# A change to a kernel

A Trainium2 kernel in raw Bass. Each change is traced through the code before it is run; then its result is given, and at the end why.

## The inputs

From the reference program:

~~~python
D_MODEL = 1024
BATCH = 1
SEQ = 1024
DEPTH = 2
N_META = 16
BLOCK_Q = 128
PAD = BLOCK_Q - N_META
HG_WIDTH = D_MODEL // 2
HG_HEADS = 4
HG_DK = HG_WIDTH // HG_HEADS
HG_DV = HG_WIDTH // HG_HEADS
HG_CHUNK = 64
DA_WIDTH = D_MODEL // 4
DA_HEADS = 4
DA_DV = DA_WIDTH // DA_HEADS
DA_DQK = DA_DV // 2
FX_WIDTH = D_MODEL // 4
FX_HEADS = 4
FX_DH = FX_WIDTH // FX_HEADS
MIX_WIDTH = HG_WIDTH + DA_WIDTH + FX_WIDTH
IN_SIZES = (HG_WIDTH, HG_WIDTH, HG_WIDTH, HG_WIDTH,
            DA_WIDTH, DA_WIDTH, DA_WIDTH,
            FX_WIDTH, FX_WIDTH, FX_WIDTH, FX_HEADS)
IN_WIDTH = sum(IN_SIZES)
N_GROUPS = 4
EXPERTS_PER_GROUP = 8
N_EXPERTS = N_GROUPS * EXPERTS_PER_GROUP
TOP_K = 2
D_EXPERT = D_MODEL // 2
MOE_BLOCK = 128
ROPE_THETA = 10000.0
EPS = 1e-6
NEG = -1e30
TINY = 1e-30
kernel_name = "hymba_hgrn2_diff_fox_hmoe"
_drawn_inputs = setup_inputs
def setup_inputs(seed: int = 0) -> dict:
    key = jax.random.key(seed)
    ks = jax.random.split(key, 20)
    nrm = jax.random.normal
    f32 = jnp.float32
    return {
        "x": nrm(ks[0], (BATCH, SEQ, D_MODEL), f32),
        "meta_tokens": nrm(ks[1], (N_META, D_MODEL), f32),
        "norm_mix": 1.0 + 0.02 * nrm(ks[2], (DEPTH, D_MODEL), f32),
        "w_in": nrm(ks[3], (DEPTH, D_MODEL, IN_WIDTH), f32) * D_MODEL ** -0.5,
        "hgrn_lb": 0.5 * nrm(ks[4], (DEPTH, HG_WIDTH), f32),
        "hgrn_norm": 1.0 + 0.02 * nrm(ks[5], (DEPTH, HG_DV), f32),
        "diff_lambda": 0.1 * nrm(ks[6], (DEPTH, 4, DA_DQK), f32),
        "diff_norm": 1.0 + 0.02 * nrm(ks[7], (DEPTH, DA_DV), f32),
        "fox_bias": 3.0 + 0.1 * nrm(ks[8], (DEPTH, FX_HEADS), f32),
        "fox_norm": 1.0 + 0.02 * nrm(ks[9], (DEPTH, FX_DH), f32),
        "w_out": nrm(ks[10], (DEPTH, MIX_WIDTH, D_MODEL), f32) * MIX_WIDTH ** -0.5,
        "norm_ffn": 1.0 + 0.02 * nrm(ks[11], (DEPTH, D_MODEL), f32),
        "w_group": nrm(ks[12], (DEPTH, D_MODEL, N_GROUPS), f32) * D_MODEL ** -0.5,
        "b_group": 0.01 * nrm(ks[13], (DEPTH, N_GROUPS), f32),
        "w_router": nrm(ks[14], (DEPTH, D_MODEL, N_EXPERTS), f32) * D_MODEL ** -0.5,
        "b_router": 0.01 * nrm(ks[15], (DEPTH, N_EXPERTS), f32),
        "w1": nrm(ks[16], (DEPTH, N_EXPERTS, D_MODEL, D_EXPERT), f32) * D_MODEL ** -0.5,
        "w3": nrm(ks[17], (DEPTH, N_EXPERTS, D_MODEL, D_EXPERT), f32) * D_MODEL ** -0.5,
        "w2": nrm(ks[18], (DEPTH, N_EXPERTS, D_EXPERT, D_MODEL), f32) * D_EXPERT ** -0.5,
        "norm_final": 1.0 + 0.02 * nrm(ks[19], (D_MODEL,), f32),
    }
def setup_inputs(seed=0):
    import zlib
    import numpy as np
    out = dict(_drawn_inputs(seed))
    spreads = {}
    factors = {'b_group': 3.755, 'b_router': 3.046, 'norm_final': 2.835}
    for name, (base, spread) in spreads.items():
        noise = np.random.default_rng([zlib.crc32(name.encode()), seed]).standard_normal(out[name].shape)
        drawn = base * np.exp(spread * noise) if base else spread * noise
        out[name] = __import__('jax').numpy.asarray(drawn.astype(out[name].dtype))
    for name, factor in factors.items():
        out[name] = (out[name] * factor).astype(out[name].dtype)
    return out
~~~

## The kernel

This version passes the check below. Parts that the changes do not touch are left out, as marked.

~~~python
import math
from contextlib import ExitStack
import numpy as np
import concourse.bass as bass
from concourse import mybir
F32 = mybir.dt.float32
I32 = mybir.dt.int32
F32R = mybir.dt.float32r
ALU = mybir.AluOpType
ACT = mybir.ActivationFunctionType
AX = mybir.AxisListType
D = 1024
SEQ = 1024
DEPTH = 2
META = 16
L = META + SEQ
P = 128
T = 1 + SEQ // P
KD = D // P
HEADS = 4
HW = 128
AW = 64
DQK = AW // 2
BAND_DA = HEADS * 4 * HW
BAND_FX = BAND_DA + HEADS * 2 * AW
BAND_V = BAND_FX + HEADS * 2 * AW
BAND_FF = BAND_V + 2 * HEADS * AW
GROUPS = 4
PER_GROUP = 8
EXPERTS = GROUPS * PER_GROUP
ROUTES = GROUPS + EXPERTS
F = D // 2
KF = F // P
EPS = 1e-6
TINY = 1e-30
NEG = -1e30
SMALL = P // 2
SPAN = P + SMALL
ROUNDS = EXPERTS
SLOTS = (ROUNDS + 2) * SPAN
assert SLOTS % P == 0 and 2 * L // (SMALL + 1) <= ROUNDS
assert (EXPERTS + (2 * L - EXPERTS) // P + 1) // 2 <= ROUNDS
LEVELS = [64, 32, 16, 8, 4, 2, 1]
NL = len(LEVELS) + 1
PHASES = 8
ONE = 1
def rows(j):
    return META if j == 0 else P
def cols(j):
    return slice(0, META) if j == 0 else slice(META + P * (j - 1), META + P * j)
def chunks(n):
    return [(a, min(a + 512, n)) for a in range(0, n, 512)]
BANK = 512
def side_of(u, j):
    return 0 if u % 2 == 0 else 3 * BANK - (META if j == T - 1 else 0)
def pieces(at, n):
    cuts = [at] + [x for x in range(512, 4096, 512) if at < x < at + n] + [at + n]
    return [(a - at, b - at) for a, b in zip(cuts, cuts[1:])]
def bundles(j):
    return [list(range(i, min(i + 4, j + 1))) for i in range(0, j + 1, 4)]
FIRST = [sum(len(bundles(i)) for i in range(j)) for j in range(T + 1)]
BUNDLES = FIRST[T]
ALL = 2 * HEADS
TILES = ALL * T
TURNS = ALL * BUNDLES
def maps_of(n):
    return 2 if n < HEADS else 1
UNITS = [(n, j, c) for n in range(ALL) for j in range(T) for c in range(maps_of(n))]
LAST = [max(u for u, (n, j, _) in enumerate(UNITS) if n * T + j == t) for t in range(TILES)]
def ahead(t):
    upto = [min(LAST[i] + 2, len(UNITS) - 1) for i in (t - 1, t) if i >= 0]
    return list(range((upto[0] if t else 1) + 1, upto[-1] + 1))
def first_turn(t):
    return t // T * BUNDLES + FIRST[t % T]
CUTS = [(0, 260), (260, 520), (520, 780), (780, L)]
PARTS = len(CUTS)
QA = [0]
QD = [0]
for n_ in range(ALL):
    QA.append(QA[-1] + (3 * PARTS if n_ < HEADS else 2 * PARTS + 1))
    QD.append(QD[-1] + PARTS)
SLOTS_OF = 6
PLAN_DA = {
    0: [["b1@6"], ["d0@2"], ["a2.0@1"], ["e0@6"], ["f0@2"], ["a2.1@1"]],
    1: [["c1@6"], [], ["a2.2@1"], ["d1@6"], [], ["e1@6", "a2.3@1"]],
    2: [["g@4"], ["f1@6"], ["b2@2"], [], [], ["c2@6"]],
    3: [["a3.0@2"], ["d2@6"], [], ["e2@6", "a3.1@2"], [], ["f2@6", "a3.2@2"]],
    4: [[], ["a3.3@2"], [], [], ["b3@6"], []],
    5: [["o@6"], ["a0.0@2+"], ["c3@6"], [], ["d3@6", "a0.1@2+"], []],
    6: [["e3@6"], ["a0.2@2+"], ["f3@6"], [], ["h@6", "a0.3@2+"], []],
    7: [[], ["b0@6+"], [], ["a1.0@6+"], [], ["a1.1@6+"]],
    8: [[], ["a1.2@6+"], [], ["a1.3@6+"], ["c0@2+"], []]}
PLAN_FX = {
    7: [[], ["a0.0@6+"], [], ["a0.1@6+"], [], ["a0.2@6+"]],
    8: [[], ["a0.3@6+"], ["a1.0@2+"], [], ["a1.1@2+"], []],
    0: [[], ["a1.2@2"], [], ["a1.3@2"], [], []],
    1: [["a2.0@6"], [], ["a2.1@6"], [], ["a2.2@6"], []],
    2: [["g@2"], [], ["a2.3@6"], [], [], ["a3.0@2"]],
    3: [[], [], ["a3.1@2"], [], [], []],
    4: [[], ["a3.2@2"], [], [], [], []],
    5: [["a3.3@2"], [], [], [], [], []],
    6: [[], [], ["o@6"], [], ["h@6"], []]}
DURING_V = [[(0, p) for p in now] for now in (
    ["a0@2"], ["b0@7"], ["a1@2"], ["c0@7"], ["d0@2", "b1@7"], ["e0@2"], ["f0@7", "a2@2"], ["c1@7"], ["d1@2", "b2@7"],
    ["e1@2"], ["f1@7", "a3@2"], ["c2@7"], ["d2@2", "b3@7"], ["e2@2"], ["f2@7", "c3@2"], ["d3@7"], ["e3@2"], ["f3@7"])]
DURING_V[15].append((1, "a0@6"))
DURING_V[17].append((1, "b0@5"))
DURING_V += [[(1, "a1@6")]]
def pieces_at(slot):
    n, at = divmod(slot, T * SLOTS_OF)
    j, s = divmod(at, SLOTS_OF)
# ... lines 112 to 114 left out
    for plan in (PLAN_DA, PLAN_FX):
        for piece in plan.get(j, [[]] * SLOTS_OF)[s]:
            target = n + 2 if piece[-1] == "+" else n + 1
            piece = piece.rstrip("+")
            if piece[0] in "ohg":
                mine = (n >= 1 or piece[0] != "g") and (plan is PLAN_DA) == (n + 1 < HEADS)
            else:
                mine = target < ALL and (plan is PLAN_DA) == (target < HEADS)
            if mine:
                out.append((n - 1 if piece[0] == "g" else n if piece[0] in "oh" else target, piece))
    return out
class Steps:
    def __init__(self, engine, semaphore, every, base=0):
        self.engine, self.semaphore, self.every, self.base = engine, semaphore, every, ONE + base
    def begin(self, turn):
        self.turn, self.n = turn, 0
        self.last = (self.semaphore, self.base + turn * self.every)
    def made(self, instruction):
        self.n += 1
        instruction.then_inc(self.semaphore, 1)
        self.last = (self.semaphore, self.base + self.turn * self.every + self.n)
    def after(self, semaphore, value):
        self.last = (semaphore, ONE + value)
    def settle(self):
        self.engine.wait_ge(*self.last)
    def end(self):
        assert self.n == self.every, (self.semaphore, self.n, self.every)
def build(nc, A, out, stop=PHASES, depth=DEPTH):
    nc.disable_value_cache = True
    with ExitStack() as ctx:
        def sb(name, shape, dt=F32):
            return ctx.enter_context(nc.sbuf_tensor(name, shape, dt))
        from_one = []
        def signal(name):
            return ctx.enter_context(nc.semaphore(name))
        def sem(name):
            from_one.append(signal(name))
            return from_one[-1]
        h = sb("h", [P, T, D])
        ident = sb("ident", [P, P])
        causal = sb("causal", [P, P])
        with nc.sbuf_tensor("gamma", [P, D], F32) as gamma:
# ... lines 157 to 185 left out
        ARENA = 41456
        with nc.sbuf_tensor("arena", [P, ARENA], F32) as arena:
            pass
        SCRATCH = KD * L + T * D
        ROUNDED = 9 * L + 2 * P + 3 * L
        below = sb("below", [P, SCRATCH])
        rounded = sb("rounded", [P, ROUNDED], F32R)
# ... lines 193 to 196 left out
            def __init__(self, at):
                self.at = at
            def take(self, *shape, parts=P):
                n = int(np.prod(shape))
                assert self.at + n <= ARENA - P, (self.at + n, ARENA)
                v = arena[0:parts, self.at:self.at + n]
                self.at += n
                if len(shape) == 2:
                    v = v.rearrange("p (a b) -> p a b", a=shape[0])
                if len(shape) == 3:
                    v = v.rearrange("p (a b c) -> p a b c", a=shape[0], b=shape[1])
                return v
        HGRN_LOADS = 2 * KD * 2 * HW + NL * P + L
# ... lines 210 to 216 left out
        QK = s.take(len(LEVELS), L)
# ... lines 218 to 224 left out
        AT = s.take(2, P)
        KtT = s.take(2, P)
        S = s.take(2, P)
# ... lines 228 to 234 left out
        def operands_of(n):
            return sets[(n + 1) % 2]
# ... lines 237 to 242 left out
        DK = rounded[:, at:at + L]
# ... lines 244 to 253 left out
        V = s.take(T, 2 * HEADS * AW)
        WT = s.take(3, 512)
# ... lines 256 to 258 left out
        SK, SQ = cos, sin
        swap = s.take(P)
        w_ff = s.take(KD, HEADS)
        fx_c = s.take(1 + 1 + HEADS)
        OT = s.take(4 * P + META)
        twice = s.take(AW)
        ah = s.take(T, AW)
        rinv_a = s.take(2, 2 * T)
        w_qk = [mix[:, 0:KD, D - 2 * P + b * P:D - P + b * P] for b in range(2)]
        def weights_in(n, j, c):
            t = n * T + j
            if n < HEADS:
                return powers[3] if c else powers[t % 3]
            return powers[(0, 3, 1, 2)[(t - HEADS * T) % 4]]
        def turned_out(j):
            if j == 0:
                return OT[0:AW, 4 * P:4 * P + META]
            return OT[:, (j - 1) % 4 * P:(j - 1) % 4 * P + P]
        def fold_of(kind):
            return {"o": range(0, 1), "h": range(1, 5), "g": range(5, T)}[kind]
# ... lines 279 to 305 left out
        E = [s.take(T, EXPERTS), s.take(T, EXPERTS)]
# ... lines 307 to 332 left out
        after = s.take(ROUNDS)
# ... lines 334 to 343 left out
        XT = s.take(KD, P)
        XS = s.take(KD, SMALL)
        sg = s.take(F)
        G = s.take(F)
        GT = s.take(KF, P)
        yb = s.take(2, D)
        assert s.at <= SCRATCH
        s = Place(SCRATCH)
        W2.append(s.take(KF, D))
        W1.append(s.take(KD, F))
        W3.append(s.take(KD, F))
        W2.append(s.take(KF, D))
        s = Place(SCRATCH + HGRN_LOADS)
        ya = s.take(2 * (T - 1), D).rearrange("p (j k) d -> p j k d", k=2)
        assert s.at + D <= ARENA - P
        ps = ctx.enter_context(nc.psum_tensor("ps", [P, 8, 512], F32))
        flat = ps[:, :, :].rearrange("p b n -> p (b n)")
        bigps = [flat[:, 0:1536], flat[:, 1536:3072]]
        xg = nc.dram_tensor("xg", (SLOTS, D), F32, kind="Internal").ap()
        decay_rows = nc.dram_tensor("decay_rows", (2, HEADS, L), F32, kind="Internal").ap()
        met, passed = signal("met"), signal("passed")
        s_start, s_par, s_x0 = signal("s_start"), signal("s_par"), signal("s_x0")
        s_init, s_initd = signal("s_init"), signal("s_initd")
        s_zero, s_zfill = signal("s_zero"), signal("s_zfill")
        s_gamma, s_clean = signal("s_gamma"), signal("s_clean")
        v_own = sem("v_own")
        n_rstd, n_u, n_tp, n_ua, n_uv, n_act = [], [], [], [], [], []
        for which in ("mixn", "ffnn", "last"):
            n_rstd.append(sem(which + "_rstd"))
            n_u.append(sem(which + "_u"))
            n_act.append(sem(which + "_act"))
            if which != "last":
                n_tp.append(sem(which + "_tp"))
                n_ua.append(sem(which + "_ua"))
                n_uv.append(sem(which + "_uv"))
        h_const, h_wfq, h_wig = signal("h_const"), signal("h_wfq"), signal("h_wig")
        h_f, h_q, h_ig, h_igc = sem("h_f"), sem("h_q"), sem("h_ig"), sem("h_igc")
        h_gexp, h_clamped, h_logf, h_diff = sem("h_gexp"), sem("h_clamped"), sem("h_logf"), sem("h_diff")
        h_decay, h_factor, h_glast = sem("h_decay"), sem("h_factor"), sem("h_glast")
        h_lvl, h_at, h_ktT, h_ktTc = sem("h_lvl"), sem("h_at"), sem("h_ktT"), sem("h_ktTc")
        h_o, h_oc, h_ds, h_S = sem("h_o"), sem("h_oc"), sem("h_ds"), sem("h_S")
        h_eg, h_ss, h_rstd, h_out = sem("h_eg"), sem("h_ss"), sem("h_rstd"), sem("h_out")
        h_v, h_a = sem("h_v"), sem("h_a")
        t_w = [signal("t_w0"), signal("t_w1")]
        t_proj, t_raw, t_perm, t_rot = sem("t_proj"), sem("t_raw"), sem("t_perm"), sem("t_rot")
        t_parts, t_rep, t_qa, t_qd = sem("t_parts"), sem("t_rep"), sem("t_qa"), sem("t_qd")
        t_dk, t_dec = sem("t_dk"), signal("t_dec")
        t_S, t_max, t_P, t_W = sem("t_S"), sem("t_max"), sem("t_P"), sem("t_W")
        t_T, t_WT, t_pv, t_oc = sem("t_T"), sem("t_WT"), sem("t_pv"), sem("t_oc")
        t_ss, t_rstd, t_out = sem("t_ss"), sem("t_rstd"), sem("t_out")
        t_row, t_ah = sem("t_row"), sem("t_ah")
        t_v, t_a = sem("t_v"), sem("t_a")
        v_w, v_t, v_p, v_c = signal("v_w"), signal("v_t"), sem("v_p"), sem("v_c")
        f_w, f_st = signal("f_w"), signal("f_st")
        f_p, f_x, f_act, f_d = (sem(n) for n in ("f_p", "f_x", "f_act", "f_d"))
        p_w = signal("p_w")
        p_tp, p_ta, p_tv, p_mm, p_h = (sem(n) for n in ("p_tp", "p_ta", "p_tv", "p_mm", "p_h"))
        r_w, r_sc, r_done = signal("r_w"), signal("r_sc"), sem("r_done")
        r_turn = sem("r_turn")
        r_lg, r_v, r_exp, r_m, r_rank, r_cnt, r_dest, r_A, r_tot = (sem(n) for n in (
            "r_lg", "r_v", "r_exp", "r_m", "r_rank", "r_cnt", "r_dest", "r_A", "r_tot"))
        m_x = [signal("m_x0"), signal("m_x1")]
        m_w13 = [signal("m_w13_0"), signal("m_w13_1")]
        m_w2 = [signal("m_w2_0"), signal("m_w2_1")]
        m_xt, m_xtc, m_h, m_e, m_v, m_g, m_gt, m_gtc, m_ya, m_yv = (sem(n) for n in (
            "m_xt", "m_xtc", "m_h", "m_e", "m_v", "m_g", "m_gt", "m_gtc", "m_ya", "m_yv"))
        m_up, m_y = [sem("m_up0"), sem("m_up1")], [sem("m_y0"), sem("m_y1")]
        m_out = [signal("m_out0"), signal("m_out1")]
        c_y = [signal(f"c_y{n}") for n in range(T // 2 + 1)]
        c_h = sem("c_h")
        s_store = signal("s_store")
        block = ctx.enter_context(nc.Block())
        ENG = 5
        def wait_alone(engine, semaphore, value):
            engine.wait_ge(semaphore, value)
            engine.sem_inc(passed, 1)
        def all_met(layer, phase):
            return layer * ((PHASES - 1) * ENG - 1) + (phase + 1) * ENG - 1
        def meet(engine, layer, phase):
            engine.sem_inc(passed, 1)
            engine.drain().then_inc(met, 1)
            wait_alone(engine, met, all_met(layer, phase))
        CLEANS = 9
        @block.sync
        def _(sp):
            def load_gamma(row):
                sp.dma_start(gamma[:, :], row.partition_broadcast(P)).then_inc(s_gamma, 16)
            sp.dma_start(ident[:, :], A["c_ident"]).then_inc(s_start, 16)
            sp.dma_start(h[0:META, 0, :], A["meta_tokens"]).then_inc(s_x0, 16)
# ... lines 433 to 445 left out
            with sp.Fori(0, depth) as layer:
                load_gamma(A["norm_mix"][layer])
                if stop > 1:
                    w = A["w_in"][layer].rearrange("(p k) c -> p k c", k=KD)
                    sp.dma_start(w_fq, w[:, :, 0:2 * HW]).then_inc(h_wfq, 16)
                    sp.dma_start(w_ig, w[:, :, 2 * HW:4 * HW]).then_inc(h_wig, 16)
                    sp.dma_start(masks, A["c_masks"]).then_inc(h_const, 16)
                    sp.dma_start(reset, A["c_reset"].partition_broadcast(P)).then_inc(h_const, 16)
                meet(sp, layer, 0)
                if stop > 1:
                    def load_qk(n):
                        b = n % 2 if n < HEADS + 2 else 1
                        at = BAND_DA + n * 2 * AW
                        w = A["w_in"][layer].rearrange("(p k) c -> p k c", k=KD)
                        sp.dma_start(w_qk[b], w[:, :, at:at + 2 * AW]).then_inc(t_w[b], 16)
                    load_qk(0)
                    load_qk(1)
                    with sp.Fori(1, HEADS) as head:
                        t = layer * HEADS + head
                        w = A["w_in"][layer].rearrange("(p k) c -> p k c", k=KD)
                        wait_alone(sp, h_q, ONE + t)
# ... lines 467 to 475 left out
                if stop > 2:
# ... lines 477 to 480 left out
                    for n in (2, 3, 4, 5):
                        wait_alone(sp, t_proj, ONE + layer * ALL * PARTS + (n - 1) * PARTS)
                        load_qk(n)
                    wait_alone(sp, f_st, layer * 32 + 32)
                    wait_alone(sp, t_dk, ONE + layer * 3 + 2)
                    for head in range(HEADS):
                        rows_of = decay_rows[0:2, head:head + 1].rearrange("a h n -> a (h n)")
                        sp.dma_start(SK[32 * head + 2:32 * head + 4], rows_of).then_inc(t_dec, 16)
                        sp.dma_start(SQ[32 * head:32 * head + 2], rows_of).then_inc(t_dec, 16)
                    wait_alone(sp, t_dk, ONE + layer * 3 + 3)
                    for n in (6, 7):
                        wait_alone(sp, t_proj, ONE + layer * ALL * PARTS + n * PARTS)
                        load_qk(n)
                    load_gamma(A["norm_ffn"][layer])
                    wait_alone(sp, t_proj, ONE + layer * ALL * PARTS + ALL * PARTS)
                    sp.dma_start(w_o, A["w_out"][layer].rearrange("(k p) c -> p k c", p=P)).then_inc(p_w, 16)
                    meet(sp, layer, 2)
                    meet(sp, layer, 3)
                if stop > 5:
                    sp.dma_start(w_r, A["w_route"][layer].rearrange("(p k) c -> p k c", k=KD)).then_inc(r_w, 16)
                    sp.dma_start(b_r, A["b_route"][layer].partition_broadcast(P)).then_inc(r_w, 16)
                    for dst, src in ((earlier, "c_earlier"), (valid, "c_valid"), (first4, "c_first4"), (first8, "c_first8"),
                                     (blk_no, "c_blk_no")):
                        sp.dma_start(dst, A[src]).then_inc(r_w, 16)
# ... lines 505 to 536 left out
        def _(act):
            nc.scalar.preload_act_table_set("natural_log_exp_and_others")
            steps = [Steps(act, n_act[0], 2 * T), Steps(act, n_act[1], 2 * T), Steps(act, n_act[2], 2 * (T - 1))]
            def norm_stats(which, turn, j, count=T, first=0):
                r, st = rows(j), steps[which]
                st.made(act.activation(junk[which][0:r], h[0:r, j, :], ACT.Square, accum_out=ss[0:r, j:j + 1]))
                st.settle()
                st.made(act.activation(lnss[0:r, j:j + 1], ss[0:r, j:j + 1], ACT.Ln, bias=eps[0:r, :],
                                       scale=1.0 / D))
                st.settle()
                act.activation(rstd[0:r, j:j + 1], lnss[0:r, j:j + 1], ACT.Exp, scale=-0.5)\
                   .then_inc(n_rstd[which], 1)
            def norm_copy(which, turn, j):
                r = rows(j)
                act.wait_ge(n_tp[which], ONE + turn * 2 * T + 2 * j + 1)
                act.activation((uT, uT2)[which][:, 0:4, cols(j)], ps[:, 2, :].rearrange("p (k n) -> p k n", k=4)[:, :, 0:r],
                               ACT.Copy).then_inc(n_ua[which], 1)
# ... lines 554 to 558 left out
            def piece_act(layer, n, piece):
# ... lines 560 to 562 left out
                x = int(piece[1])
                (lo, hi), H0 = CUTS[x], layer * ALL * PARTS
                ops, done = operands_of(n), layer * QA[ALL] + QA[n]
                if kind == "a" and n < HEADS:
                    act.wait_ge(t_proj, ONE + H0 + n * PARTS + x + 1)
                    act.wait_ge(t_parts, ONE + layer * HEADS * PARTS + n * PARTS + x)
                    act.activation(raw[:, 0:hi - lo], ps[:, bank, 0:hi - lo], ACT.Copy).then_inc(t_raw, 1)
                elif kind == "a":
                    act.wait_ge(t_proj, ONE + H0 + n * PARTS + x + 1)
                    act.activation(ops[1][AW:2 * AW, lo:hi], ps[AW:2 * AW, bank, 0:hi - lo], ACT.Copy).then_inc(t_qa, 1)
                    act.wait_ge(t_qa, ONE + done + 2 * x + 1)
                    act.activation(ops[1][0:AW, lo:hi], ops[1].bitcast(F32)[AW:2 * AW, lo:hi], ACT.Copy)\
                       .then_inc(t_qa, 1)
                else:
                    g = "cde".index(kind)
                    act.wait_ge(t_rep, ONE + layer * HEADS * 4 * PARTS + n * 4 * PARTS + 4 * x + g + 1)
                    act.activation(ops[g][:, lo:hi], ps[:, bank, 0:hi - lo], ACT.Copy).then_inc(t_qa, 1)
            def during_act(layer, at):
                for n, piece in DURING_V[at - 1] if at else []:
                    piece_act(layer, n, piece)
            def pieces_act(layer, slot):
                for n, piece in pieces_at(slot - 1):
                    piece_act(layer, n, piece)
            def decay_act(layer, n):
                act.wait_ge(t_dec, layer * 2 * HEADS * 16 + 2 * HEADS * 16)
                act.activation(operands_of(n)[3], SQ, ACT.Copy, scale=fx_c[:, 2 + n - HEADS:3 + n - HEADS])\
                   .then_inc(t_qa, 1)
            def attend_act(layer):
                U0, G0, J0 = layer * len(UNITS), layer * TURNS, layer * TILES
                def exps(u):
                    n, j, c = UNITS[u]
                    t, r, wide_, side, at = n * T + j, rows(j), META + P * j, side_of(u, j), 2 * j + c
                    act.wait_ge(t_max, ONE + U0 + u + 1)
                    if c == 0 and t >= 3:
                        act.wait_ge(t_T, ONE + G0 + first_turn(t - 2 if t <= HEADS * T else t - 3))
                    act.activation(weights_in(n, j, c)[0:r, 0:wide_], flat[0:r, side:side + wide_], ACT.Exp,
                                   bias=negmax[0:r, at:at + 1], accum_out=rowsum[0:r, at:at + 1]).then_inc(t_P, 1)
                def turned(t, b):
                    n, j = divmod(t, T)
                    g, tiles, r = first_turn(t) + b, bundles(j)[b], rows(j)
                    act.wait_ge(t_T, ONE + G0 + g + 1)
                    if g >= 3:
                        act.wait_ge(t_pv, ONE + G0 + g - 2)
                    wide_ = r if j == 0 else P * len(tiles)
                    act.activation(WT[0:r, g % 3, 0:wide_], ps[0:r, 5, 0:wide_], ACT.Copy).then_inc(t_WT, 1)
                def copy_out(t):
                    n, j = divmod(t, T)
                    at = t % 2 * P
                    act.wait_ge(t_pv, ONE + G0 + first_turn(t + 1))
                    done = (layer * ALL + n) * 3
                    if j == 0 and n:
                        act.wait_ge(t_row, ONE + done - 2)
                    if j == 1:
                        act.wait_ge(t_row, ONE + done)
                    if j == 5:
                        act.wait_ge(t_row, ONE + done + 2)
                    act.activation(turned_out(j), ps[0:P if j else AW, 7, at:at + rows(j)], ACT.Copy).then_inc(t_oc, 1)
                exps(0)
                exps(1)
                for t in range(TILES + 2):
                    n, j = divmod(t, T)
                    slot = t * SLOTS_OF
                    if j == 4 and 1 <= n < ALL:
                        head_rstd(t_ss, t_a, t_rstd, layer * ALL + n - 1, AW)
                    new = ahead(t) if t < TILES else []
                    late = new[1:] if n < HEADS and j == T - 2 else []
                    mine = 1 <= t <= TILES and (t - 1) // T < HEADS
                    parts_ = len(bundles((t - 1) % T)) if mine else 0
                    if new:
# ... lines 632 to 642 left out
                    pieces_act(layer, slot + 3)
                    if parts_ > 1:
                        turned(t - 1, 1)
                    pieces_act(layer, slot + 4)
                    if parts_ > 2:
                        turned(t - 1, 2)
                    for u in late:
                        exps(u)
                    pieces_act(layer, slot + 5)
                    if HEADS - 1 <= n < ALL - 1 and j == (6 if n < HEADS else 5):
                        decay_act(layer, n + 1)
                head_rstd(t_ss, t_a, t_rstd, layer * ALL + ALL - 1, AW)
            def head_rstd(ready, own, done, turn, width):
                act.wait_ge(ready, ONE + turn + 1)
                act.activation(lnss[:, :], ss[:, :], ACT.Ln, bias=eps[:, :], scale=1.0 / width).then_inc(own, 1)
                act.wait_ge(own, ONE + turn + 1)
                act.activation(rstd[:, :], lnss[:, :], ACT.Exp, scale=-0.5).then_inc(done, 1)
            with act.Fori(0, depth) as layer:
                act.wait_ge(s_x0, 16 * T)
# ... lines 662 to 675 left out
                        def copy_ig(j):
                            r = rows(j)
                            act.wait_ge(h_ig, ONE + t * T + j + 1)
                            if j == 0:
                                act.wait_ge(h_o, ONE + t * T)
                                act.wait_ge(h_ds, ONE + t * (T - 1))
                                act.wait_ge(h_out, ONE + t)
                            act.activation(ig[0:r, j, :], ps[0:r, 6 + j % 2, 0:2 * HW], ACT.Copy).then_inc(h_igc, 1)
# ... lines 684 to 721 left out
                    def copy_v(j):
                        act.wait_ge(v_p, ONE + layer * T + j + 1)
                        act.activation(V[0:rows(j), j, :], ps[0:rows(j), 3 + j % 2, :], ACT.Copy).then_inc(v_c, 1)
# ... lines 725 to 744 left out
                    def copy_mT(j):
                        act.wait_ge(p_tp, ONE + layer * 2 * T + 2 * j + 1)
                        act.wait_ge(p_mm, ONE + layer * T + max(j - 1, 0))
                        act.activation(mT[:, j % 2, 0:4, 0:rows(j)],
                                       ps[:, 6, :].rearrange("p (k n) -> p k n", k=4)[:, :, 0:rows(j)],
                                       ACT.Copy).then_inc(p_ta, 1)
# ... lines 751 to 833 left out
        def _(pe):
            def norm_turn(which, turn, j):
                pe.wait_ge(n_u[which], ONE + turn * T + j + 1)
                pe.wait_ge(n_ua[which], ONE + turn * T + j)
                pe.wait_ge(n_uv[which], ONE + turn * T + j)
                for k in range(KD):
                    bank = 2 if k < 4 else 5
                    mm = pe.transpose(ps[:, bank, (k % 4) * P:(k % 4 + 1) * P], mix[:, j, k * P:(k + 1) * P],
                                      ident[:, :])
                    if k % 4 == 3:
                        mm.then_inc(n_tp[which], 1)
            pe.wait_ge(s_start, 16)
            def project(dst, w, lo, hi):
                for a, b in chunks(L):
                    for k in range(KD):
                        mm = pe.matmul(dst[0:hi - lo, a:b], w[:, k, lo:hi], uT[:, k, a:b],
                                       start=(k == 0), stop=(k == KD - 1))
                return mm
            pending = {bank: [] for bank in range(8)}
            scored = {}
            def take_bank(bank):
                for semaphore, value in pending[bank]:
                    wait_alone(pe, semaphore, value)
                pending[bank] = []
            def piece_pe(layer, n, piece):
# ... lines 859 to 871 left out
                    mm.then_inc(t_row, 1)
                    pending[bank] = [(t_ah, ONE + (layer * ALL + n) * 3 + "ohg".index(kind) + 1)]
                    return
                x = int(piece[1])
                (lo, hi), ops = CUTS[x], operands_of(n)
                H0 = layer * HEADS * PARTS + n * PARTS
                out = ps[:, bank, 0:hi - lo]
                if kind == "a":
                    part = [2 * int(piece[3]), 2 * int(piece[3]) + 1] if piece[2] == "." else range(KD)
                    b = n % 2 if n < HEADS + 2 else 1
                    nth = n // 2 + 1 if n < HEADS + 2 else n - 2
                    if x == 0 and 0 in part:
                        pe.wait_ge(t_w[b], layer * (48 if b == 0 else 80) + nth * 16)
                    for k in part:
                        mm = pe.matmul(out, w_qk[b][:, k, :], uT[:, k, lo:hi], start=(k == 0), stop=(k == KD - 1),
                                       skip_group_check=True)
                    if KD - 1 not in part:
                        return
                    mm.then_inc(t_proj, 1)
                    if n < HEADS:
                        pending[bank] = [(t_raw, ONE + H0 + x + 1)]
                    else:
# ... lines 894 to 899 left out
                else:
                    g = "cdef".index(kind)
                    if g == 0:
                        pe.wait_ge(t_parts, ONE + H0 + x + 1)
                    pe.matmul(out, sel[:, 2 * g, :], xh[(n * PARTS + x) % 2][:, 0:hi - lo], start=True, stop=False)
                    pe.matmul(out, sel[:, 2 * g + 1, :], xl[(n * PARTS + x) % 2][:, 0:hi - lo], start=False, stop=True)\
                      .then_inc(t_rep, 1)
                    if kind == "f":
                        pending[bank] = [(t_qd, ONE + layer * QD[ALL] + QD[n] + x + 1)]
                    else:
                        pending[bank] = [(t_qa, ONE + layer * QA[ALL] + QA[n] + 3 * x + g + 1)]
            def during_pe(layer, at):
                for n, piece in DURING_V[at]:
                    piece_pe(layer, n, piece)
            def pieces_pe(layer, slot):
                for n, piece in pieces_at(slot):
                    piece_pe(layer, n, piece)
            def attend_pe(layer):
                U0, G0, J0 = layer * len(UNITS), layer * TURNS, layer * TILES
                def scores(u):
                    n, j, c = UNITS[u]
                    r, wide_, side, ops = rows(j), META + P * j, side_of(u, j), operands_of(n)
                    if j == 0 and c == 0:
                        pe.wait_ge(t_qa, ONE + layer * QA[ALL] + QA[n + 1])
                        pe.wait_ge(t_qd, ONE + layer * QD[ALL] + QD[n + 1])
                    if n == HEADS and j == 0:
                        pe.wait_ge(t_dk, ONE + layer * 3 + 3)
                    for bank in range(side // BANK, (side + wide_ - 1) // BANK + 1):
                        take_bank(bank)
                        scored[bank] = u
                    if u >= 2:
                        pe.wait_ge(t_P, ONE + U0 + u - (0 if j == T - 1 and c == 1 else 1))
                    pairs_ = [(ops[2 * c], ops[2 * c + 1])] if n < HEADS else \
                        [(ops[0], ops[1]), (ops[0], ops[2]), (ops[3], DK)]
# ... lines 934 to 961 left out
                def outputs(t, b):
                    n, j = divmod(t, T)
                    g, r, at = first_turn(t) + b, rows(j), t % 2 * P
                    wait_alone(pe, t_WT, ONE + G0 + g + 1)
                    if b == 0 and t:
                        wait_alone(pe, t_oc, ONE + J0 + t)
                    for m, i in enumerate(bundles(j)[b]):
                        half = i % 2 * AW
                        mm = pe.matmul(ps[half:half + AW, 7, at:at + r], V[0:rows(i), i, n * AW:(n + 1) * AW],
                                       WT[0:rows(i), g % 3, m * P:m * P + r], start=(i < 2), stop=(i >= j - 1),
                                       skip_group_check=True)
                    mm.then_inc(t_pv, 1)
# ... lines 974 to 976 left out
                for t in range(TILES + 2):
                    n, j = divmod(t, T)
                    slot = t * SLOTS_OF
                    new = ahead(t) if t < TILES else []
                    late = new[1:] if n < HEADS and j == T - 2 else []
                    parts_ = len(bundles((t - 1) % T)) if 1 <= t <= TILES else 0
                    if new:
# ... lines 984 to 1006 left out
            with pe.Fori(0, depth) as layer:
# ... lines 1008 to 1099 left out
                    def turn_mix(j):
                        r = rows(j)
                        pe.wait_ge(p_ta, ONE + layer * T + j)
                        pe.wait_ge(p_tv, ONE + layer * T + j)
                        for k in range(KD):
                            mm = pe.transpose(ps[:, 6 + k // 4, (k % 4) * P:(k % 4 + 1) * P],
                                              mix[:, j, k * P:(k + 1) * P], ident[:, :])
                            if k % 4 == 3:
                                mm.then_inc(p_tp, 1)
# ... lines 1109 to 1127 left out
                if stop > 5:
# ... lines 1129 to 1144 left out
                    W = T * EXPERTS
# ... lines 1146 to 1155 left out
                    def turn_big(lo, hi):
                        for c in range(lo, hi):
                            mm = pe.transpose(ps[:, 5 + c // 4, (c % 4) * P:(c % 4 + 1) * P],
                                              xb[:, 0, c * P:(c + 1) * P], ident[:, :])
                        mm.then_inc(m_xt, 1)
# ... lines 1161 to 1276 left out
        def _(v):
            def norm_apply(which, turn, j, count=T):
                r = rows(j)
                v.wait_ge(n_rstd[which], ONE + turn * T + j + (1 if which < 2 else 0))
                perm = "p (n k) -> p k n"
                v.scalar_tensor_tensor(
                    out=mix[0:r, j, :].rearrange("p (k n) -> p k n", k=KD) if which < 2 else mix[0:r, j, :],
                    in0=h[0:r, j, :].rearrange(perm, k=KD) if which < 2 else h[0:r, j, :],
                    scalar=rstd[0:r, j:j + 1],
                    in1=gamma[0:r, :].rearrange(perm, k=KD) if which < 2 else gamma[0:r, :],
                    op0=ALU.mult, op1=ALU.mult).then_inc(n_u[which], 1)
            def norm_copy(which, turn, j):
                v.wait_ge(n_tp[which], ONE + turn * 2 * T + 2 * j + 2)
                v.tensor_copy((uT, uT2)[which][:, 4:8, cols(j)], ps[:, 5, :].rearrange("p (k n) -> p k n", k=4)[:, :, 0:rows(j)])\
                 .then_inc(n_uv[which], 1)
# ... lines 1292 to 1338 left out
            def squares(st, x, sq, ready, turn):
                st.settle()
                st.made(v.tensor_tensor(sq, x, x, ALU.mult))
                st.settle()
                v.tensor_reduce(ss[:, :], sq, AX.X, ALU.add).then_inc(ready, 1)
                st.after(ready, turn + 1)
            def piece_dve(layer, n, piece):
                kind, bank = piece[0], int(piece[-1])
                if kind in "cde" or piece[2:4] in (".0", ".1", ".2"):
                    return
                if kind in "ohg":
                    tiles, scale = fold_of(kind), rinv_a[:, n % 2, 0:2 * T:2]
                    first, count, done = tiles[0], len(tiles), (layer * ALL + n) * 3 + "ohg".index(kind) + 1
                    v.wait_ge(t_row, ONE + done)
                    if kind == "o":
                        v.tensor_scalar(ah[0:META, 0, :], ps[0:META, bank, 0:AW], scale[0:META, 0:1], None, ALU.mult)\
                         .then_inc(t_ah, 1)
                    else:
                        v.tensor_tensor(ah[:, first:first + count, :],
                                        ps[:, bank, 0:count * AW].rearrange("p (j w) -> p j w", w=AW),
                                        scale[:, first:first + count].unsqueeze(2).to_broadcast([P, count, AW]), ALU.mult)\
                         .then_inc(t_ah, 1)
                    return
                x = int(piece[1])
                (lo, hi), st, ops = CUTS[x], ats, operands_of(n)
                g = n * PARTS + x
                wide_, H0 = hi - lo, layer * HEADS * PARTS + n * PARTS
                if kind == "b":
                    v.wait_ge(t_perm, ONE + H0 + x + 1)
                    if g:
                        v.wait_ge(t_rep, ONE + layer * HEADS * 4 * PARTS + 4 * (g - 1))
                    v.tensor_tensor(rot[g % 2][:, 0:wide_], ps[:, bank, 0:wide_], sin[:, lo:hi], ALU.mult)\
                     .then_inc(t_rot, 1)
# ... lines 1372 to 1375 left out
                elif kind == "f":
                    v.wait_ge(t_rep, ONE + 4 * H0 + 4 * x + 4)
                    v.tensor_copy(ops[3][:, lo:hi], ps[:, bank, 0:wide_]).then_inc(t_qd, 1)
                elif kind == "a" and n >= HEADS:
                    v.wait_ge(t_proj, ONE + layer * ALL * PARTS + n * PARTS + x + 1)
                    st.made(v.tensor_scalar(ops[0][0:AW, lo:hi], ps[0:AW, bank, 0:wide_], AW ** -0.5, None, ALU.mult))
                    st.settle()
# ... lines 1383 to 1390 left out
            def split_dve(layer, n, piece):
                if piece[0] != "b":
                    return
                x, st = int(piece[1]), ats
                wide_, g = CUTS[x][1] - CUTS[x][0], n * PARTS + x
                st.settle()
                st.made(v.tensor_copy(xh[g % 2][:, 0:wide_], raw[:, 0:wide_]))
                st.settle()
                v.tensor_tensor(xl[g % 2][:, 0:wide_], raw[:, 0:wide_], xh[g % 2].bitcast(F32)[:, 0:wide_], ALU.subtract)\
                 .then_inc(t_parts, 1)
            def during_dve(layer, at):
                for n, piece in DURING_V[at - 2] if at >= 2 else []:
                    split_dve(layer, n, piece)
                for n, piece in DURING_V[at - 1] if 1 <= at <= len(DURING_V) else []:
                    piece_dve(layer, n, piece)
            def pieces_dve(layer, slot):
                for n, piece in pieces_at(slot - 2):
                    split_dve(layer, n, piece)
                for n, piece in pieces_at(slot - 1):
                    piece_dve(layer, n, piece)
            def attend_dve(layer):
                U0, G0, J0, st = layer * len(UNITS), layer * TURNS, layer * TILES, ats
                def peak(u):
                    n, j, c = UNITS[u]
                    r, wide_, side, at = rows(j), META + P * j, side_of(u, j), 2 * j + c
                    v.wait_ge(t_S, ONE + U0 + u + 1)
                    v.tensor_reduce(negmax[0:r, at:at + 1], flat[0:r, side:side + wide_], AX.X, ALU.max, negate=True)\
                     .then_inc(t_max, 1)
# ... lines 1419 to 1432 left out
                def turned(t, b):
                    n, j = divmod(t, T)
                    g, tiles, r = first_turn(t) + b, bundles(j)[b], rows(j)
                    v.wait_ge(t_T, ONE + G0 + g + 1)
                    v.wait_ge(t_pv, ONE + G0 + g - 2)
                    wide_ = r if j == 0 else P * len(tiles)
                    v.tensor_copy(WT[0:r, g % 3, 0:wide_], ps[0:r, 5, 0:wide_]).then_inc(t_WT, 1)
                def mixed(n):
                    at = 4 * HW + n * AW
                    return mix[:, :, at:at + AW]
                def finish_squares(n):
                    v.wait_ge(t_ah, ONE + (layer * ALL + n + 1) * 3)
                    if n >= HEADS:
                        v.wait_ge(t_proj, ONE + layer * ALL * PARTS + min(n + 2, ALL) * PARTS)
                    st.made(v.tensor_tensor(mixed(n), ah, ah, ALU.mult))
                    st.settle()
                    v.tensor_reduce(ss[:, :], mixed(n), AX.X, ALU.add).then_inc(t_ss, 1)
                    st.after(t_ss, layer * ALL + n + 1)
                def finish(n):
                    v.wait_ge(t_rstd, ONE + layer * ALL + n + 1)
                    gains = gain_da if n < HEADS else gain_fx
                    st.made(v.tensor_tensor(ah, ah, rstd[:, :].unsqueeze(2).to_broadcast([P, T, AW]),
                                            ALU.mult))
                    st.settle()
                    v.tensor_tensor(mixed(n), ah, gains[:, bass.ds(layer, 1), :].to_broadcast([P, T, AW]),
                                    ALU.mult).then_inc(t_out, 1)
                peak(0)
                peak(1)
                for t in range(TILES + 1):
                    n, j = divmod(t, T)
                    slot = t * SLOTS_OF
                    new = ahead(t) if t < TILES else []
                    late = new[1:] if n < HEADS and j == T - 2 else []
                    mine = t >= 1 and (t - 1) // T >= HEADS
                    parts_ = len(bundles((t - 1) % T)) if mine else 0
# ... lines 1468 to 1498 left out
                    if n == HEADS - 1 and j == 5:
                        v.wait_ge(t_rep, ONE + (layer + 1) * HEADS * 4 * PARTS)
                        v.wait_ge(t_dec, layer * 2 * HEADS * 16 + 2 * HEADS * 16)
                        v.tensor_copy(DK, SK).then_inc(t_dk, 1)
                piece_dve(layer, ALL - 1, "g@6")
                finish_squares(ALL - 1)
                finish(ALL - 1)
                v.wait_ge(t_out, ONE + layer * ALL + ALL)
            with v.Fori(0, depth) as layer:
                v.wait_ge(s_gamma, layer * 32 + 16)
# ... lines 1509 to 1514 left out
                if stop > 1:
# ... lines 1516 to 1519 left out
                    with v.Fori(0, HEADS) as head:
# ... lines 1521 to 1544 left out
                        def halves(x, li, part):
                            n = LEVELS[li]
                            lo = 0 if n < META else META
                            return x[:, lo:L].rearrange("p (b s n) -> p b s n", s=2, n=n)[:, :, part, :]
                        def differences(i):
                            X = hX[i % 2]
# ... lines 1551 to 1568 left out
                        def factors(i):
                            X = hX[i % 2]
# ... lines 1571 to 1586 left out
                        def within(j):
                            r = rows(j)
                            v.wait_ge(h_lvl, ONE + t * T + j + 1)
                            lo = 0 if j else sum(n >= META for n in LEVELS)
                            A_ = bigps[j % 2][0:r, 0:NL * P].rearrange("p (l n) -> p l n", l=NL)[:, lo:NL, 0:r]
                            hg.made(v.tensor_tensor(A_, A_, masks[0:r, lo:NL, 0:r], ALU.mult))
                            hg.settle()
                            v.wait_ge(h_o, ONE + t * T + max(j - 1, 0))
                            v.tensor_reduce(AT[0:r, j % 2, 0:r], A_.rearrange("p l n -> p n l"), AX.X, ALU.add)\
                             .then_inc(h_at, 1)
                            hg.after(h_at, t * T + j + 1)
# ... lines 1598 to 1665 left out
                    def copy_mT(j):
                        v.wait_ge(p_tp, ONE + layer * 2 * T + 2 * j + 2)
                        v.wait_ge(p_mm, ONE + layer * T + max(j - 1, 0))
                        v.tensor_copy(mT[:, j % 2, 4:8, 0:rows(j)],
                                      ps[:, 7, :].rearrange("p (k n) -> p k n", k=4)[:, :, 0:rows(j)])\
                         .then_inc(p_tv, 1)
# ... lines 1672 to 1687 left out
                    def do(ins):
                        rs.made(ins)
                        rs.settle()
                    def first_max(x, m, order, t_, o_, n):
                        do(v.tensor_reduce(m, x, AX.X, ALU.max))
                        do(v.tensor_tensor(t_, x, m.unsqueeze(2).to_broadcast([P, T, n]), ALU.is_ge))
                        do(v.tensor_tensor(t_, t_, order.unsqueeze(1).to_broadcast([P, T, n]), ALU.mult))
                        do(v.tensor_reduce(tm, t_, AX.X, ALU.max))
                        do(v.tensor_tensor(o_, t_, tm.unsqueeze(2).to_broadcast([P, T, n]), ALU.is_ge))
# ... lines 1697 to 1778 left out
                    def over(x):
                        return x.unsqueeze(1).to_broadcast([P, T, EXPERTS])
# ... lines 1781 to 1797 left out
                    def expert_of(out, ends, number):
                        do(v.tensor_tensor(cmp[0:1], ends[0:1].unsqueeze(1).to_broadcast([1, ROUNDS, EXPERTS]),
                                           number[0:1].unsqueeze(2).to_broadcast([1, ROUNDS, EXPERTS]), ALU.is_le))
                        do(v.tensor_reduce(out[0:1], cmp[0:1], AX.X, ALU.add))
# ... lines 1802 to 1882 left out
def constants():
# ... lines 1884 to 1928 left out
    c["c_first4"] = np.tile(np.arange(GROUPS, 0, -1, dtype=f), (P, 1))
    c["c_first8"] = np.tile(np.arange(PER_GROUP, 0, -1, dtype=f), (P, 1))
    c["c_blk_no"] = np.tile(np.arange(ROUNDS, dtype=f), (P, 1))
# ... lines 1932 to 1953 left out
def kernel(**inputs):
    import concourse.bacc as bacc
    from concourse.bass_utils import run_bass_kernel_spmd
    arrays = layout({k: np.asarray(v) for k, v in inputs.items()})
    arrays.update(constants())
    nc = bacc.Bacc("TRN2", target_bir_lowering=False, num_devices=1)
    args = {k: nc.dram_tensor(k, v.shape, mybir.dt.from_np(v.dtype), kind="ExternalInput").ap()
            for k, v in arrays.items()}
    out = nc.dram_tensor("out", (1, SEQ, D), F32, kind="ExternalOutput").ap()
    build(nc, args, out)
    r = run_bass_kernel_spmd(nc, [arrays], core_ids=[0])
    return r.results[0]["out"]
~~~

## The check

Each version is built for the chip and then run in the instruction-level simulator with its race detector on. The run must end, and the outputs must be finite and agree with the reference within bounds. A version can fail by a data race, a semaphore race, a deadlock, NaN or inf, wrong values, a read of memory that it has not written, or a refusal by the build. The simulator fills memory that was never written with NaN and refuses most reads of bytes that still belong to an earlier tile.

## Change 1, to the kernel above

~~~diff
--- before.py
+++ after.py
@@ -91,15 +91,15 @@
     7: [[], ["b0@6+"], [], ["a1.0@6+"], [], ["a1.1@6+"]],
     8: [[], ["a1.2@6+"], [], ["a1.3@6+"], ["c0@2+"], []]}
 PLAN_FX = {
-    7: [[], ["a0.0@6+"], [], ["a0.1@6+"], [], ["a0.2@6+"]],
-    8: [[], ["a0.3@6+"], ["a1.0@2+"], [], ["a1.1@2+"], []],
-    0: [[], ["a1.2@2"], [], ["a1.3@2"], [], []],
-    1: [["a2.0@6"], [], ["a2.1@6"], [], ["a2.2@6"], []],
-    2: [["g@2"], [], ["a2.3@6"], [], [], ["a3.0@2"]],
-    3: [[], [], ["a3.1@2"], [], [], []],
-    4: [[], ["a3.2@2"], [], [], [], []],
-    5: [["a3.3@2"], [], [], [], [], []],
-    6: [[], [], ["o@6"], [], ["h@6"], []]}
+    6: [["a3.3@6"], [], [], ["h@6"], [], ["a0.0@6+"]],
+    7: [[], ["a0.1@6+"], [], ["a0.2@6+"], [], []],
+    8: [["a0.3@6+"], [], ["a1.0@2+"], [], ["a1.1@2+"], []],
+    0: [[], ["a1.2@2"], [], [], ["a1.3@2"], []],
+    1: [[], ["a2.0@6"], [], [], ["a2.1@6"], []],
+    2: [["g@2"], [], ["a2.2@6"], [], [], []],
+    3: [[], ["a2.3@6"], [], [], [], []],
+    4: [[], ["a3.0@6"], [], [], ["a3.1@6"], []],
+    5: [[], ["o@2"], ["a3.2@6"], [], [], []]}
 DURING_V = [[(0, p) for p in now] for now in (
     ["a0@2"], ["b0@7"], ["a1@2"], ["c0@7"], ["d0@2", "b1@7"], ["e0@2"], ["f0@7", "a2@2"], ["c1@7"], ["d1@2", "b2@7"],
     ["e1@2"], ["f1@7", "a3@2"], ["c2@7"], ["d2@2", "b3@7"], ["e2@2"], ["f2@7", "c3@2"], ["d3@7"], ["e3@2"], ["f3@7"])]
@@ -265,6 +265,9 @@
         ah = s.take(T, AW)
         rinv_a = s.take(2, 2 * T)
         w_qk = [mix[:, 0:KD, D - 2 * P + b * P:D - P + b * P] for b in range(2)]
+        w_qk.append(gamma[:, :].rearrange("p (k c) -> p k c", k=KD))
+        def weights_of(n):
+            return 2 if n == ALL - 2 else n % 2
         def weights_in(n, j, c):
             t = n * T + j
             if n < HEADS:
@@ -384,7 +387,7 @@
         h_o, h_oc, h_ds, h_S = sem("h_o"), sem("h_oc"), sem("h_ds"), sem("h_S")
         h_eg, h_ss, h_rstd, h_out = sem("h_eg"), sem("h_ss"), sem("h_rstd"), sem("h_out")
         h_v, h_a = sem("h_v"), sem("h_a")
-        t_w = [signal("t_w0"), signal("t_w1")]
+        t_w = [signal("t_w0"), signal("t_w1"), signal("t_w2")]
         t_proj, t_raw, t_perm, t_rot = sem("t_proj"), sem("t_raw"), sem("t_perm"), sem("t_rot")
         t_parts, t_rep, t_qa, t_qd = sem("t_parts"), sem("t_rep"), sem("t_qa"), sem("t_qd")
         t_dk, t_dec = sem("t_dk"), signal("t_dec")
@@ -454,7 +457,7 @@
                 meet(sp, layer, 0)
                 if stop > 1:
                     def load_qk(n):
-                        b = n % 2 if n < HEADS + 2 else 1
+                        b = weights_of(n)
                         at = BAND_DA + n * 2 * AW
                         w = A["w_in"][layer].rearrange("(p k) c -> p k c", k=KD)
                         sp.dma_start(w_qk[b], w[:, :, at:at + 2 * AW]).then_inc(t_w[b], 16)
@@ -488,11 +491,12 @@
                         sp.dma_start(SK[32 * head + 2:32 * head + 4], rows_of).then_inc(t_dec, 16)
                         sp.dma_start(SQ[32 * head:32 * head + 2], rows_of).then_inc(t_dec, 16)
                     wait_alone(sp, t_dk, ONE + layer * 3 + 3)
-                    for n in (6, 7):
-                        wait_alone(sp, t_proj, ONE + layer * ALL * PARTS + n * PARTS)
-                        load_qk(n)
+                    wait_alone(sp, t_rep, ONE + (layer + 1) * HEADS * 4 * PARTS)
+                    load_qk(6)
+                    wait_alone(sp, t_proj, ONE + layer * ALL * PARTS + 6 * PARTS)
+                    load_qk(7)
+                    wait_alone(sp, t_proj, ONE + layer * ALL * PARTS + ALL * PARTS)
                     load_gamma(A["norm_ffn"][layer])
-                    wait_alone(sp, t_proj, ONE + layer * ALL * PARTS + ALL * PARTS)
                     sp.dma_start(w_o, A["w_out"][layer].rearrange("(k p) c -> p k c", p=P)).then_inc(p_w, 16)
                     meet(sp, layer, 2)
                     meet(sp, layer, 3)
@@ -649,7 +653,7 @@
                     for u in late:
                         exps(u)
                     pieces_act(layer, slot + 5)
-                    if HEADS - 1 <= n < ALL - 1 and j == (6 if n < HEADS else 5):
+                    if HEADS - 1 <= n < ALL - 1 and j == 6:
                         decay_act(layer, n + 1)
                 head_rstd(t_ss, t_a, t_rstd, layer * ALL + ALL - 1, AW)
             def head_rstd(ready, own, done, turn, width):
@@ -878,10 +882,10 @@
                 out = ps[:, bank, 0:hi - lo]
                 if kind == "a":
                     part = [2 * int(piece[3]), 2 * int(piece[3]) + 1] if piece[2] == "." else range(KD)
-                    b = n % 2 if n < HEADS + 2 else 1
-                    nth = n // 2 + 1 if n < HEADS + 2 else n - 2
+                    b = weights_of(n)
+                    nth = 1 if b == 2 else n // 2 + 1
                     if x == 0 and 0 in part:
-                        pe.wait_ge(t_w[b], layer * (48 if b == 0 else 80) + nth * 16)
+                        pe.wait_ge(t_w[b], layer * (48, 64, 16)[b] + nth * 16)
                     for k in part:
                         mm = pe.matmul(out, w_qk[b][:, k, :], uT[:, k, lo:hi], start=(k == 0), stop=(k == KD - 1),
                                        skip_group_check=True)
@@ -1351,6 +1355,7 @@
                     first, count, done = tiles[0], len(tiles), (layer * ALL + n) * 3 + "ohg".index(kind) + 1
                     v.wait_ge(t_row, ONE + done)
                     if kind == "o":
+                        v.wait_ge(t_out, ONE + layer * ALL + n)
                         v.tensor_scalar(ah[0:META, 0, :], ps[0:META, bank, 0:AW], scale[0:META, 0:1], None, ALU.mult)\
                          .then_inc(t_ah, 1)
                     else:
~~~

### Trace

1. Hunks in diff order.
   - `PLAN_FX` moves the projection pieces and the `o` and `h` folds. Banks 2 and 6; `o` goes to bank 2 at j=5.
   - `w_qk` gains a third view, over `gamma`, and `weights_of` picks the buffer.
   - `t_w` gains `t_w2`.
   - `load_qk` uses `weights_of`.
   - SP: head 6 now loads after `t_rep`, head 7 after `t_proj` 6*PARTS, gamma after `t_proj` 8*PARTS.
   - `decay_act` runs at j=6 for n=3..6.
   - `piece_pe` takes new `nth` values and layer strides.
   - `piece_dve` kind `o` gains a wait on `t_out`.

2. Buffers and counts. `weights_of` gives 0 for heads 0, 2, 4; 1 for heads 1, 3, 5, 7; 2 for head 6. Loads per layer are 3, 4 and 1, so 48, 64 and 16, which equals `(48, 64, 16)[b]`. `nth = n // 2 + 1` gives 1, 2, 3 on buffer 0 and 1, 2, 3, 4 on buffer 1; buffer 2 uses 1. Head 7 in layer 1 waits 64+64=128, the eighth load. Each target is reached only by the full sum.

3. Can two loads in flight share one of these semaphores? Load 5 waits `t_proj` 16 (heads 0..3), which follows PE's wait for load 3. Load 7 waits 24, after PE waited for load 5. Buffer 0 behaves the same with 2 and 4. No two loads overlap on one semaphore.

4. New operand. `gamma` is `[P, D]` F32, so the view is [128, 8, 128], the shape of the other two. `w_qk[b][:, k, :]` is a contiguous 128-column F32 stationary operand in SBUF, legal for PE. The printed `signal`/`sem` calls come to about 140, so one more stays below the 256 on the core, of which some are reserved.

5. Who else holds the gamma bytes? `norm_apply` reads them before the phase meetings. Tensors that might share the address after `with nc.sbuf_tensor("gamma"...)` are in left-out lines. The load of head 6 follows `t_dk` 3 and `t_rep` (layer+1)*64, so every printed replication matmul and the vector work feeding it is over. The printed code names no other user afterwards. After head 6, `load_gamma(norm_ffn)` waits `t_proj` 32, which includes all reads of buffer 2. The DMA into it had landed, since PE waited on `t_w[2]`.

6. SP order. `wait_alone` also raises `passed`. Before: three waits on `t_proj` (24, 28, 32). After: `t_rep`, 24, 32. Still three, so a total of `passed` is unchanged on SP. `t_rep` reaches 64 per layer from 4 heads x 4 parts x 4 kinds, while n=2, so that wait ends.

7. Does head 7 load too late? Head 5's `a3.3@6` is at n=4, j=6, s0. That gives `t_proj` 24. Head 7's `a0.0@6+` is first at n=5, j=6, s5. Head 6's first piece is at n=4, j=6, s5; its load needs `t_dk` 3, made at n=3, j=5. No cycle.

8. Plan run by hand for FX. Bank 6: a3.3 (j6 s0), h (s3), a0.0 (s5), a0.1 and a0.2 (j7 s1, s3), a0.3 (j8 s0). Bank 2: a1.0, a1.1 (j8 s2, s4), a1.2, a1.3 (j0 s1, s4), g (j2 s0). Bank 6: a2.0, a2.1 (j1), a2.2 (j2 s2), a2.3 (j3 s1), a3.0, a3.1 (j4), a3.2 (j5 s2). `o@2` (j5 s1) lies between bank 6 pieces but on bank 2. No accumulation group has another piece of its bank inside it, and all four quarters of each x appear in order.

9. Bank 2 against scores. Only j=8 is wide enough (1040 columns, or start 1520) to touch bank 2. In FX those scores are issued at t with j=6, after `o@2`, and `scores` calls `take_bank`, whose pending entry is the `t_ah` of `o`. For n=3 the j=8 scores come at j=7. `a1.0@2+` stays at j=8 s2 where it was. Closed.

10. Mixed plans at n=2. j=6 takes `h@6` at s4 from `PLAN_DA` and `a0.0@6+` (target 4) at s5 from `PLAN_FX`. This is one slot apart on bank 6. PE must wait for `t_ah`, and DVE reads `h` in its own slot 5 call. Could DVE be stuck first? At n=2 DVE has no `turned` (`mine` needs heads >= 4) and `late` exists only at j=7. The exact order is partly left out; nothing printed makes DVE need a later PE instruction.

11. Operand sets. Head n+2 shares its set with head n. Its a0 finishes at j=8 s0 and is written at slot 1. Head n's last scores were issued at j=6 (FX) or j=7 (n=2, 3), before that projection. The Trainium skill states that matmuls complete in program order, so the wait on `t_proj` covers those reads.

12. `decay_act`. The count of `t_qa` needs eight increments from the a pieces, then the decay. a3.3 at j=6 s0 is copied by ACT in slot 1, and the decay follows slot 5 of j=6. a0 of the next head reaches ACT only at j=8 slot 1. So `done + 2 * x + 1` stays exact. FX `scores` of the next head's j=0 appears at j=7 (at n=3 at j=8) and waits QA[n+1], which ACT has reached without needing it.

13. `mixed(n)` over the weights. mixed(4), mixed(5) occupy columns 768..895, buffer 0, last read by head 4. mixed(6), mixed(7) occupy buffer 1. `finish_squares` waits 24, 28, 32, 32, so head 7 is projected before mixed(6) is written. Those counts are reached at j=6 of n=4, 5, 6, before the respective next head's squares.

14. The new wait `t_out >= ONE + layer*8 + n` sits on DVE, which itself issues `finish(n-1)`. If `finish` came later in its stream, DVE would hang. The call lines are left out. ACT makes the rstd at the start of j=4. DA's `o` already runs on DVE at j=5 slot 1 and overwrites `ah`, so `finish` has to be ahead of it there or head n-1 would be wrong. FX's `o` is at j=5 slot 2, later than that. For n=0 in layer 0 the target is ONE, the starting value. Nothing printed gives FX a later `finish`.

15. `h` moved from s4 to s3 of j=6. It needs copy_out(4), hence the outputs of tile 4, two tiles back. ACT (at n=3) or DVE (at the later heads) issues `turned(t - 1, 1)` after slot 3, but that concerns tile 5. PE's placement of the last outputs of tile 4 is left out; no printed line puts it behind slot 3. `copy_out(5)` waits for the `h` row at a later tile, so OT is not overwritten early.

16. Weighing. Counts, banks, operand sets and the reuse of `gamma` all close. What stays open is order in left-out lines: `finish` against `o`, outputs against `h`, and the one-slot distance on bank 6. The riskiest new access is head 6's weights in `gamma`, closed by the `t_rep` wait in front and the `t_proj` 8*PARTS wait behind. The forecast is a pass, with deadlock as the main alternative.

Verdict before the run: it passes the check (chance of passing: 76 in 100).

### Result

The version passed the check. It also gave the right result on a Trainium2 chip.

## Why change 1 passed

A near version failed with a data race:

~~~text
RaceCondition: Single-core race (core 0)
READ(rounded) without proper synchronization with prior op WRITE(rounded) which is Activation instruction #498, but this READ is only synchronized with Activation instructions through #495.
Prior Instruction I-4057 : ACT Activation wait:S[t_proj]>=R[Activation_tmp_4054] out=[dt.float32r@rounded_set+816924:[[12736, 64], [1, 260]]] in=[dt.float32@ps_set+265216:[[4096, 64], [1, 260]], 0, 1, 0] func=ActivationFunctionType.Copy  update:S[t_qa]++1
[cut]
~~~

From that version to this one:

~~~diff
--- before.py
+++ after.py
@@ -654,5 +654,5 @@
                         exps(u)
                     pieces_act(layer, slot + 5)
-                    if HEADS - 1 <= n < ALL - 1 and j == (6 if n < HEADS else 5):
+                    if HEADS - 1 <= n < ALL - 1 and j == 6:
                         decay_act(layer, n + 1)
                 head_rstd(t_ss, t_a, t_rstd, layer * ALL + ALL - 1, AW)
~~~

The easiest place to break was the count on `t_qa`. An FX head gives `2*PARTS+1` = 9 increments: eight from its four "a" pieces and one from `decay_act`. The second copy of piece 3 waits for `ONE + done + 2 * x + 1`, the seventh increment, meant to be its own first copy.

The new plan puts `"a3.3@6"` at j=6, slot 0, so ACT copies it in slot 1. `j == 6` runs `decay_act` after slot 5, which keeps decay ninth.

The near version kept `j == (6 if n < HEADS else 5)`. For n=4..6 decay then ran at the end of j=5 as increment seven, so the wait was already met when the first copy of piece 3 was issued. The message fits: an ACT copy of 64 partitions by 260 columns from PSUM into `rounded`, waiting on `t_proj` and raising `t_qa`, is read without being synchronised. The reader is not printed in full; it is likely the second copy, reading `ops[1].bitcast(F32)[AW:2 * AW, lo:hi]`.

The rule comes from the code and the message: a counting wait proves its producer only if no other increment on that semaphore can take its place. In the old plan, `a3.3` at j=5, slot 0, kept decay ninth.

The trace in hindsight. The forecast was right. Step 12 decided it: eight increments from the "a" pieces, then decay, with the copy in slot 1 and `decay_act` after slot 5. It did not say that `j == 5` would make decay the seventh increment, which is the near version's fault.

Steps 5, 10, 14 and 15 leaned on left-out lines: who else holds the bytes of `gamma`, the exact order on bank 6, where `finish` stands before the FX `o`, and where the outputs of tile 4 are issued. The passing run settles the order in steps 10, 14 and 15 for the simulator, and finds no unordered use of `gamma`; the chip run gave the right result.

To carry over. When pieces of work are moved between slots and several kinds of instruction raise one counting semaphore, list its increments in issue order again and check that each wait's value is still reached by the increment it was written for.
